# Conditioned transformer layer: two gated FFNs, differential attention and pooling branch

A Trainium2 kernel in Tile, and a series of changes to it. Each change is traced through the code, then its result is given.

The kernel runs one layer on 512 latent and 256 context tokens: a gated FFN, a differential-attention branch merged with a windowed-pooling branch, and a second gated FFN with a final norm. Nearly all large products split fp32 operands into a high and a low part and sum three TensorE matmuls into PSUM banks, which ScalarE and VectorE evacuate. `mods` holds nine blocks of eight modulation columns for two streams. `StartMods` fills blocks 0 and 1, and seven `Mod` objects fill blocks 2 to 8 during the first FFN, through a `pending` list that `between` pops between matmul groups. Tiles come from pools whose slots are shared by tag, and semaphores are derived from the order in which the code writes and reads each tile.

## The inputs

The reference program's inputs, by name, type and shape:

~~~text
x: float32 [1, 512, 1024]
c: float32 [1, 1024]
ctx: float32 [1, 256, 1024]
c_ctx: float32 [1024]
w_mod: float32 [1, 1024, 9216]
b_mod: float32 [1, 9216]
g_norm: float32 [1, 3, 1024]
w_ffn_gu: float32 [1, 2, 1024, 5632]
w_ffn_down: float32 [1, 2, 2816, 1024]
w_in: float32 [1, 1024, 5632]
lambda_q1: float32 [1, 64]
lambda_k1: float32 [1, 64]
lambda_q2: float32 [1, 64]
lambda_k2: float32 [1, 64]
g_subln: float32 [1, 128]
w_pool: float32 [1, 4, 128, 128]
pool_scale: float32 [1, 512]
w_branch_attn: float32 [1, 1024, 1024]
w_branch_pool: float32 [1, 512, 1024]
w_out: float32 [1, 1024, 1024]
g_final: float32 [1024]
~~~

## The kernel

This version passes the check below.

~~~python
from collections import deque
from contextlib import ExitStack
import numpy as np
import concourse.bass as bass
import concourse.tile as tile
from concourse import mybir
from concourse._compat import with_exitstack
F32 = mybir.dt.float32
F32R = mybir.dt.float32r
AF = mybir.ActivationFunctionType
ALU = mybir.AluOpType
AX = mybir.AxisListType
PSUM = bass.MemoryType.PSUM
P = 128
D = 1024
KT = D // P
SEQ = 512
CTX = 256
KEYS = SEQ + CTX
FF = 2816
NJ = FF // P
HEADS = 8
WINDOWS = (2, 4, 8, 16)
GRID_W = 64
EPS = 1e-6
OUT_SCALE = 0.8
CHUNKS = (4, 4, 4, 4, 2, 4)
PARTS = 4
FILL_0, FILL_A, FILL_B = 3.9, 2.6, 2.6
Q_COL, K_COL, V_COL, U_COL, G_COL = 0, 1024, 2048, 3072, 3584
V_W = U_COL - V_COL
def shape_constants():
    t = np.arange(SEQ)
    row, col = t // GRID_W, t % GRID_W
    half = 16
    freqs = np.float32(10000.0) ** (-np.arange(half, dtype=np.float32) / np.float32(half))
    cs = np.zeros((2, P, SEQ), np.float32)
    for d in range(P):
        pos = row if (d % 64) < 32 else col
        ang = pos.astype(np.float32) * freqs[d % 16]
        cs[0, d] = np.cos(ang)
        cs[1, d] = np.sin(ang) * np.float32(-1.0 if d % 32 < 16 else 1.0)
    edge = np.zeros((len(WINDOWS), 16), np.float32)
    for g, w in enumerate(WINDOWS):
        lo = np.clip(t - w // 2, 0, SEQ)
        hi = np.clip(t + w - w // 2, 0, SEQ)
        r = np.float32(w) / (hi - lo).astype(np.float32)
        edge[g] = np.concatenate([r[:8], r[-8:]])
    edge = np.ascontiguousarray(np.broadcast_to(edge, (P,) + edge.shape))
    return {"rope": np.ascontiguousarray(cs.transpose(1, 0, 2)), "edge": edge,
            "ident": np.eye(P, dtype=np.float32)}
class Filler:
    def __init__(self):
        self.queue = deque()
        self.debt = 0.0
    def add(self, gen):
        self.queue.append(gen)
    def run(self, us):
        us += self.debt
        while us > 0 and self.queue:
            try:
                us -= next(self.queue[0])
            except StopIteration:
                self.queue.popleft()
        self.debt = us if self.queue else 0.0
    def finish(self, gen):
        while gen in self.queue:
            for _ in self.queue[0]:
                pass
            self.queue.popleft()
        self.debt = 0.0
@with_exitstack
def tile_layer(ctx: ExitStack, tc: tile.TileContext, a: dict, out: bass.AP):
    nc = tc.nc
    pool = lambda name, stack=ctx, **kw: stack.enter_context(
        tc.tile_pool(name=name, reuse_waits="tile", **kw))
    cst = pool("cst", bufs=1)
    wts = pool("wts", bufs=4)
    tmp = pool("tmp", bufs=8)
    hp = pool("hp", bufs=1)
    xo = pool("xo", bufs=1)
    dr = ctx.enter_context(tc.tile_pool(name="dr", bufs=1, space=bass.MemoryType.DRAM))
    LAT, CX = 0, 1
    def f32(ap):
        return ap.bitcast(F32)
    def scratch(n=512):
        t = tmp.tile([P, 512], F32, name="tmp")
        return t[:, 0:n]
    def split(hi, lo, src, lo_engine=None):
        nc.scalar.activation(out=hi, in_=src, func=AF.Copy)
        (lo_engine or nc.vector).tensor_tensor(out=lo, in0=src, in1=f32(hi), op=ALU.subtract)
    def weights(src, lo_engine=None):
        _, k, n = src.shape
        raw = wts.tile([P, 1024], F32, name="w_raw", bufs=3)
        hi = wts.tile([P, 1024], F32R, name="w_hi")
        lo = wts.tile([P, 1024], F32R, name="w_lo")
        v = lambda t: t[:, 0:k * n].rearrange("p (k n) -> p k n", n=n)
        nc.sync.dma_start(out=v(raw), in_=src)
        split(hi[:, 0:k * n], lo[:, 0:k * n], raw[:, 0:k * n], lo_engine)
        return v(hi), v(lo)
    def mm3(outs, wh, wl, acts, start, stop):
        for o, (ah, al) in zip(outs, acts):
            nc.tensor.matmul(out=o, lhsT=wh, rhs=ah, start=start, stop=False)
            nc.tensor.matmul(out=o, lhsT=wh, rhs=al, start=False, stop=False)
        for o, (ah, al) in zip(outs, acts):
            nc.tensor.matmul(out=o, lhsT=wl, rhs=ah, start=False, stop=stop)
        return sum(o.shape[-1] for o in outs) * 3 / 2400.0
    ident = cst.tile([P, P], F32, name="ident")
    c_col, bm_col, gn_col, gf_col, pscale_col, sub_col, NV = 0, 16, 88, 112, 120, 124, 125
    vecs = cst.tile([P, NV], F32, name="vecs")
    nc.sync.dma_start(out=vecs, in_=a["vecs"])
    vec = lambda c: vecs[:, c:c + 1]
    ones = cst.tile([P, P], F32, name="ones")
    nc.vector.memset(ones, 1.0)
    mean_w = cst.tile([P, P], F32, name="mean_w")
    nc.vector.memset(mean_w, 1.0 / D)
    eps = cst.tile([P, 1], F32, name="eps")
    nc.vector.memset(eps, EPS)
    eps_o = cst.tile([P, 1], F32, name="eps_o")
    nc.vector.memset(eps_o, EPS * 2.0 ** -16)
    cond = cst.tile([P, KT, 32], F32, name="cond")
    nc.vector.memset(cond, 0.0)
    dummy = cst.tile([P, 1], F32, name="dummy")
    psum_stack = ExitStack()
    psum = {"ring": pool("ps_a", psum_stack, bufs=7, space=PSUM)}
    ps_m = pool("ps_m", psum_stack, bufs=1, space=PSUM)
    def bank(n=512):
        t = psum["ring"].tile([P, 512], F32, name="ps")
        return t[:, 0:n]
    def table(func, after):
        nc.scalar.activation(out=dummy, in_=after[:, 0:1], func=func, scale=0.0, bias=eps)
    table(AF.Silu, eps)
    for s in range(2):
        nc.scalar.activation(out=cond[:, :, s], in_=vecs[:, c_col + 8 * s:c_col + 8 * s + 8], func=AF.Silu)
    gsub = cst.tile([P, 1], F32, name="gsub")
    nc.vector.tensor_scalar(out=gsub, in0=vec(sub_col), scalar1=OUT_SCALE * 2.0 ** -8, scalar2=None, op0=ALU.mult)
    edge = cst.tile([P, 4, 16], F32, name="edge")
    nlam = cst.tile([P, 1], F32, name="nlam")
    def lambdas():
        lrow = scratch(256).rearrange("p (a b) -> p a b", b=64)
        nc.sync.dma_start(out=lrow, in_=a["lams"].broadcast_to([P, 4, 64]))
        lp = scratch(128).rearrange("p (a b) -> p a b", b=64)
        nc.vector.tensor_tensor(out=lp, in0=lrow[:, 0::2, :], in1=lrow[:, 1::2, :], op=ALU.mult)
        ls = cst.tile([P, 2], F32, name="ls")
        nc.vector.tensor_reduce(out=ls, in_=lp, axis=AX.X, op=ALU.add)
        nc.scalar.activation(out=ls, in_=ls, func=AF.Exp)
        nc.vector.tensor_tensor(out=nlam, in0=ls[:, 1:2], in1=ls[:, 0:1], op=ALU.subtract)
        nc.vector.tensor_scalar(out=nlam, in0=nlam, scalar1=-0.2, scalar2=None, op0=ALU.add)
    mods = cst.tile([P, 72, 2], F32, name="mods")
    half = cst.tile([P, 48], F32, name="half")
    nc.vector.memset(half, 0.0)
    nc.vector.memset(half[:, 16:32], 1.0)
    class StartMods:
        def __init__(self, part):
            self.part, self.tiles = part, {}
        def load(self, kt):
            wm = sw.tile([P, 2, 4, W0], F32, name="wm")
            nc.sync.dma_start(out=wm, in_=a["wm0"][self.part][:, kt:kt + 2].rearrange("p k h (l w) -> p k (h l) w", w=W0))
            for q in range(2):
                self.tiles[kt + q] = wm[:, q]
        def step(self, kt):
            if kt == 0:
                self.acc = ps_m.tile([P, 512], F32, name="acc")
            for j in range(4):
                nc.tensor.matmul(out=self.acc[32 * j:32 * j + 32, 0:W0], lhsT=cond[:, kt, :],
                                 rhs=self.tiles[kt][:, j, :], start=(kt == 0), stop=(kt == KT - 1))
        def finish(self):
            row = scratch(W0)
            nc.vector.tensor_copy(out=row, in_=self.acc[:, 0:W0])
            tp = bank(P)
            nc.tensor.transpose(out=tp, in_=row, identity=ident)
            b0 = 2 * self.part
            nc.vector.tensor_tensor(
                out=mods[:, 0:2 * KT].rearrange("p (h b) s -> p h b s", h=2)[:, :, b0:b0 + 2, :],
                in0=tp.rearrange("p (h l c) -> p h l c", h=2, l=2)[:, :, :, 0:2],
                in1=vecs[:, bm_col:bm_col + 2 * KT].rearrange("p (h b) -> p h b", h=2)[:, :, b0:b0 + 2]
                .unsqueeze(3).broadcast_to([P, 2, 2, 2]), op=ALU.add)
    class Mod:
        def __init__(self, i, pool_, streams, after=None):
            self.i, self.pool, self.streams, self.after = i, pool_, streams, after
        def step(self, kt):
            if kt % 2 == 0:
                self.wm = self.pool.tile([P, 2, D], F32, name="wm")
                if self.after is not None:
                    nc.gpsimd.tensor_copy(out=self.wm[:, 0, 0:1], in_=self.after)
                nc.gpsimd.dma_start(out=self.wm, in_=a["wm"][self.i - 2, kt // 2])
            if kt == 0:
                self.acc = [self.pool.tile([P, D], F32, name="macc", bufs=3) for _ in self.streams]
            for s, acc in zip(self.streams, self.acc):
                wm, c = self.wm[:, kt % 2], cond[:, kt, s:s + 1]
                if kt:
                    nc.vector.scalar_tensor_tensor(out=acc, in0=wm, scalar=c, in1=acc, op0=ALU.mult, op1=ALU.add)
                else:
                    nc.vector.tensor_scalar(out=acc, in0=wm, scalar1=c, scalar2=None, op0=ALU.mult)
        def total(self):
            n, w = len(self.streams), D // 4
            ps = ps_m.tile([P, 512], F32, name="acc")[:, 0:w]
            for j in range(4):
                for s in range(n):
                    nc.tensor.matmul(out=ps[32 * j:32 * j + 32, :], lhsT=half[:, 16 - 16 * s:48 - 16 * s],
                                     rhs=self.acc[s][:, j * w:(j + 1) * w], start=(s == 0), stop=(s == n - 1))
            self.row = scratch(w)
            nc.scalar.activation(out=self.row, in_=ps, func=AF.Copy)
        def finish(self):
            n = len(self.streams)
            tp = bank(8 * n)
            for c in range(2):
                nc.tensor.matmul(out=tp[:, 4 * n * c:4 * n * (c + 1)], lhsT=self.row[:, c * P:(c + 1) * P],
                                 rhs=ident[:, 0::32 // n], start=True, stop=True)
            b = 8 * self.i
            nc.vector.tensor_tensor(
                out=mods[:, b:b + 8, 0:n].rearrange("p (l c) s -> p l c s", c=2),
                in0=tp.rearrange("p (c l s) -> p l c s", c=2, s=n),
                in1=vecs[:, bm_col + b:bm_col + b + 8].rearrange("p (l c) -> p l c", c=2).unsqueeze(3)
                .broadcast_to([P, 4, 2, n]), op=ALU.add)
    def mod(i, kt, s):
        return mods[:, 8 * i + kt, s:s + 1]
    def scale_vec(i, norm, kts=range(KT), ns=2):
        n = len(kts)
        t = mods[:, 8 * i + kts[0]:8 * i + kts[0] + n, 0:ns]
        g = vecs[:, gn_col + 8 * norm + kts[0]:gn_col + 8 * norm + kts[0] + n]
        nc.vector.scalar_tensor_tensor(out=t, in0=t, scalar=1.0, in1=g.unsqueeze(2).broadcast_to([P, n, ns]),
                                       op0=ALU.add, op1=ALU.mult)
    def gate_vec(i, ns=2):
        t = mods[:, 8 * i:8 * i + 8, 0:ns]
        nc.vector.tensor_scalar(out=t, in0=t, scalar1=0.5, scalar2=None, op0=ALU.mult)
    def square_acc(acc, x, first):
        if first:
            nc.scalar.activation(out=acc, in_=x, func=AF.Square)
        else:
            sq = scratch(x.shape[-1])
            nc.scalar.activation(out=sq, in_=x, func=AF.Square)
            nc.vector.tensor_tensor(out=acc, in0=acc, in1=sq, op=ALU.add)
    def spread(cols):
        n = cols.shape[-1]
        o = bank(n * P)
        for t in range(n):
            nc.tensor.transpose(out=o[:, t * P:(t + 1) * P], in_=cols[:, t:t + 1].broadcast_to([P, P]), identity=ident)
        return o
    def norm_rows(acc):
        n = acc.shape[-1]
        m = bank(n)
        nc.tensor.matmul(out=m, lhsT=mean_w, rhs=acc, start=True, stop=True)
        r = scratch(n)
        nc.scalar.activation(out=r, in_=m, func=AF.Sqrt, bias=eps)
        nc.vector.reciprocal(out=r, in_=r)
        return r
    def norm_apply(x, r, scale, shift, hi, lo, use_pool):
        t = scratch(x.shape[-1])
        nc.vector.scalar_tensor_tensor(out=t, in0=x, scalar=scale, in1=r, op0=ALU.mult, op1=ALU.mult)
        if use_pool:
            nc.scalar.activation(out=t, in_=t, func=AF.Identity, bias=shift)
            split(hi, lo, t, nc.gpsimd)
        else:
            nc.scalar.activation(out=hi, in_=t, func=AF.Identity, bias=shift)
            nc.vector.scalar_tensor_tensor(out=lo, in0=t, scalar=shift, in1=f32(hi), op0=ALU.add, op1=ALU.subtract)
    class Norm:
        def __init__(self, acc, xs, x0, s, scale_i, shift_i, h):
            self.acc, self.xs, self.x0, self.s, self.scale_i, self.shift_i, self.h = acc, xs, x0, s, scale_i, shift_i, h
        def stats(self):
            self.r = norm_rows(self.acc)
        def apply(self, kts, use_pool=True):
            x0, n, s = self.x0, self.acc.shape[-1], self.s
            for kt in kts:
                norm_apply(self.xs[kt][:, x0:x0 + n], self.r, mod(self.scale_i, kt, s), mod(self.shift_i, kt, s),
                           self.h[kt][:, 0, x0:x0 + n], self.h[kt][:, 1, x0:x0 + n], use_pool)
        def inserts(self, first):
            r = {first: self.stats}
            later = KT - 1 - first
            for q in range(later):
                kts = range(KT * q // later, KT * (q + 1) // later)
                r[first + 1 + q] = lambda kts=kts: self.apply(kts)
            return r
    hl = [hp.tile([P, 2, SEQ], F32R, name=f"hl{k}") for k in range(KT)]
    def stream_tile():
        t = xo.tile([P, KT, SEQ], F32, name="xo")
        return t, [t[:, k, :] for k in range(KT)]
    xl_all, xl = stream_tile()
    hctx_stack = ExitStack()
    hcp = pool("hcp", hctx_stack, bufs=1, side="right")
    HCW = CTX + 8
    hc_new = lambda: [hcp.tile([P, 2, HCW], F32R, name=f"hc{k}")[:, :, 0:CTX] for k in range(KT)]
    hc = hc_new()
    def h_act(h, kt, t0, t1):
        return h[kt][:, 0, t0:t1], h[kt][:, 1, t0:t1]
    class Hidden:
        def __init__(self, w_gu, j, apool, streams):
            self.w_gu, self.j, self.apool, self.streams = w_gu, j, apool, streams
            self.w = [None, None]
            self.ps = [None, None]
        def prepare(self, part):
            self.w[part] = weights(self.w_gu[part * NJ + self.j, 0])
        def products(self, part, kts, which=None):
            if self.w[part] is None:
                self.prepare(part)
            if self.ps[part] is None:
                self.ps[part] = [bank(n) for _, _, n in self.streams]
            wh, wl = self.w[part]
            idx = range(len(self.streams)) if which is None else which
            us = 0
            for kt in kts:
                us += mm3([self.ps[part][i] for i in idx], wh[:, kt, :], wl[:, kt, :],
                          [h_act(self.streams[i][0], kt, self.streams[i][1], self.streams[i][1] + self.streams[i][2])
                           for i in idx], kt == 0, kt == KT - 1)
            return us
        def close(self):
            total = sum(n for _, _, n in self.streams)
            self.hi = self.apool.tile([P, total], F32R, name="act_hi")
            self.lo = self.apool.tile([P, total], F32R, name="act_lo")
            off = 0
            for i, (_, _, n) in enumerate(self.streams):
                g = scratch(n)
                nc.scalar.activation(out=g, in_=self.ps[0][i], func=AF.Silu)
                nc.vector.tensor_tensor(out=g, in0=g, in1=self.ps[1][i], op=ALU.mult)
                split(self.hi[:, off:off + n], self.lo[:, off:off + n], g)
                off += n
            return self
        def all(self, between=None):
            self.products(0, range(KT))
            if between:
                between()
            self.products(1, range(KT))
            return self.close()
    no_after = lambda *_: None
    def ffn_down(w_down, j0, acts, spans, after=no_after, held=None, lo_engine=None):
        n = len(acts)
        held = {} if held is None else held
        for i in range(KT):
            i0 = i - i % 2
            if i0 not in held:
                held[i0] = weights(w_down[i0 // 2, 0, :, j0:j0 + n], lo_engine)
            wh, wl = held[i0]
            ws = slice((i - i0) * P, (i - i0 + 1) * P)
            outs = [bank(s[1]) for s in spans]
            for k in range(n):
                mm3(outs, wh[:, k, ws], wl[:, k, ws],
                    [(acts[k].hi[:, o:o + m], acts[k].lo[:, o:o + m]) for o, m, *_ in spans],
                    k == 0, k == n - 1)
            for po, (o, m, xs, x0, gate_i, s) in zip(outs, spans):
                xa = xs[i][:, x0:x0 + m]
                nc.vector.scalar_tensor_tensor(out=xa, in0=po, scalar=mod(gate_i, i, s), in1=xa,
                                               op0=ALU.mult, op1=ALU.add)
                after(i, s, x0, xa)
            yield i
    def run(gen, inserts=None):
        for i in gen:
            if inserts and i in inserts:
                inserts[i]()
    def ffn_chunks(w_gu, w_dn, apool, streams, spans, first, between, last):
        j, prev = 0, None
        for ci, nj in enumerate(CHUNKS):
            acts = []
            for jj in range(nj):
                acts.append(first.pop(0) if first else Hidden(w_gu, j + jj, apool, streams).all(between))
                if between:
                    between(ci, jj)
                if prev and (jj == nj - 1 if ci == len(CHUNKS) - 1 else jj == 0):
                    run(ffn_down(w_dn, *prev, spans), between and {i: between for i in (1, 3, 5)})
            prev = (j, acts)
            j += nj
        last(*prev)
    class Stats:
        def __init__(self):
            self.acc = {}
        def __call__(self, i, s, x0, xa):
            if i == 0:
                self.acc[s, x0] = scratch(xa.shape[-1])
            square_acc(self.acc[s, x0], xa, i == 0)
    ffn_stack = ExitStack()
    xcp = pool("xcp", ffn_stack, bufs=1)
    xc_all = xcp.tile([P, KT, CTX], F32, name="xc")
    xc = [xc_all[:, k, :] for k in range(KT)]
    start_stack = ExitStack()
    sp = pool("sp", start_stack, bufs=4)
    W0 = D // (2 * PARTS)
    sw = pool("sw", start_stack, bufs=3 * PARTS)
    nc.sync.dma_start(out=xc_all, in_=a["cT"])
    for hf in range(2):
        ks = slice(4 * hf, 4 * hf + 4)
        nc.sync.dma_start(out=xl_all[:, ks], in_=a["xT"][:, ks])
    nc.scalar.dma_start(out=ident, in_=a["ident"])
    first_groups = [StartMods(p) for p in range(PARTS)]
    for kt in range(0, KT, 2):
        first_groups[0].load(kt)
    ssq = cst.tile([P, 6], F32, name="ssq")
    ss = bank(6)
    sqs = {}
    for s, xs, n in ((CX, xc, CTX), (LAT, xl, SEQ)):
        acc = sp.tile([P, n], F32, name=f"sq{s}", bufs=1)
        for kt in range(KT):
            if kt == 0:
                nc.scalar.activation(out=acc, in_=xs[kt], func=AF.Square)
            else:
                sq = sp.tile([P, SEQ], F32, name="sq")[:, 0:n]
                nc.scalar.activation(out=sq, in_=xs[kt], func=AF.Square)
                nc.vector.tensor_tensor(out=acc, in0=acc, in1=sq, op=ALU.add)
        for t in range(n // P):
            i = 2 * (1 - s) + t
            nc.tensor.matmul(out=ss[:, i:i + 1], lhsT=acc[:, t * P:(t + 1) * P], rhs=mean_w[:, 0:1], start=True, stop=True)
    nc.scalar.activation(out=ssq, in_=ss, func=AF.Sqrt, bias=eps)
    nc.vector.reciprocal(out=ssq, in_=ssq)
    rs = {}
    for s, i0, n in ((CX, 0, 2), (LAT, 2, 4)):
        rs[s] = scratch(n * P)
        nc.scalar.activation(out=rs[s], in_=spread(ssq[:, i0:i0 + n]), func=AF.Copy)
    w_gu1, w_dn1 = a["gu"][0], a["dn"][0]
    both = [(hl, 0, SEQ), (hc, 0, CTX)]
    KP = KT // PARTS
    first = [Hidden(w_gu1, j, None, both) for j in range(2)]
    early = [(first[0], 0), (first[0], 1), (first[1], 0)]
    for kt in range(KT):
        first_groups[0].step(kt)
    first_groups[0].finish()
    for p in range(PARTS):
        kts = range(p * KP, (p + 1) * KP)
        if p < len(early):
            early[p][0].prepare(early[p][1])
        if p + 1 < PARTS:
            for kt in range(0, KT, 2):
                first_groups[p + 1].load(kt)
        scale_vec(1, 0, kts)
        for kt in kts:
            for s, xs, h in ((CX, xc, hc), (LAT, xl, hl)):
                norm_apply(xs[kt], rs[s], mod(1, kt, s), mod(0, kt, s), h[kt][:, 0, :], h[kt][:, 1, :], False)
        pieces = [(u, kt) for n, u in enumerate(early) if n <= p for kt in (range((p + 1) * KP) if n == p else kts)]
        pieces.sort(key=lambda q: q[1])
        if p + 1 < PARTS:
            g = first_groups[p + 1]
            for kt in range(KT):
                for (h_, part), k in pieces[len(pieces) * kt // KT:len(pieces) * (kt + 1) // KT]:
                    h_.products(part, [k])
                g.step(kt)
            g.finish()
        else:
            for (h_, part), k in pieces:
                h_.products(part, [k])
    start_stack.close()
    modp = pool("modp", ffn_stack, bufs=2)
    actp = pool("actp", ffn_stack, bufs=7)
    for h_ in first:
        h_.apool = actp
    first[0].close()
    first[1].products(1, range(KT))
    first[1].close()
    pending = []
    for i in range(2, 9):
        m = Mod(i, modp, (LAT, CX) if i < 5 else (LAT,), hl[KT - 1][:, 0, 0:1].bitcast(F32) if i == 2 else None)
        for kts in (((0,), (1, 2), (3,), (4,), (5, 6), (7,)) if i == 2 else ((0, 1), (2, 3), (4, 5), (6, 7))):
            pending.append([lambda m=m, kt=kt: m.step(kt) for kt in kts])
        pending += [[m.total], [m.finish]]
    def between(ci=None, jj=None):
        for f in pending.pop(0) if pending else ():
            f()
        if (ci, jj) == (1, 0):
            gate_vec(2)
        if (ci, jj) == (len(CHUNKS) - 1, 0):
            assert not pending
            scale_vec(4, 1)
            scale_vec(7, 2, ns=1)
            gate_vec(8, 1)
            nc.sync.dma_start(out=edge, in_=a["edge"])
            lambdas()
    def last1(j0, acts):
        nonlocal hl, hc
        hl = [hp.tile([P, 2, SEQ], F32R, name=f"hl{k}") for k in range(KT)]
        hc = hc_new()
        st, held = Stats(), {}
        run(ffn_down(w_dn1, j0, acts, [(SEQ, CTX, xc, 0, 2, CX)], st, held, nc.gpsimd), {1: lambda: table(AF.Sqrt, st.acc[CX, 0])})
        run(ffn_down(w_dn1, j0, acts, [(0, 256, xl, 0, 2, LAT)], st, held),
            Norm(st.acc[CX, 0], xc, 0, CX, 4, 3, hc).inserts(1))
        run(ffn_down(w_dn1, j0, acts, [(256, 256, xl, 256, 2, LAT)], st, held),
            Norm(st.acc[LAT, 0], xl, 0, LAT, 4, 3, hl).inserts(1))
        return Norm(st.acc[LAT, 256], xl, 256, LAT, 4, 3, hl)
    norm_last = []
    ffn_chunks(w_gu1, w_dn1, actp, both, [(0, SEQ, xl, 0, 2, LAT), (SEQ, CTX, xc, 0, 2, CX)],
               first, between, lambda *p: norm_last.append(last1(*p)))
    x_dram = dr.tile([KT, P, SEQ], F32, name="x_dram")
    psum_stack.close()
    ffn_stack.close()
    psum_att = ExitStack()
    psum["ring"] = pool("ps_b", psum_att, bufs=4, space=PSUM)
    ps_s = pool("ps_s", psum_att, bufs=2, space=PSUM)
    att = ExitStack()
    rp = pool("rp", att, bufs=1)
    vp = pool("vp", att, bufs=12)
    qp = pool("qp", att, bufs=2)
    ep = pool("ep", att, bufs=4)
    pp = pool("pp", att, bufs=1)
    sm = pool("sm", att, bufs=4)
    rope = rp.tile([P, 2, SEQ], F32, name="rope")
    nc.sync.dma_start(out=rope, in_=a["rope"])
    swap = [(i + 16) % 32 for i in range(32)]
    top, bot = slice(0, 64), slice(64, 128)
    def in_unit(col):
        return a["wi"][col // P - (V_W // P if col >= U_COL else 0), 0]
    def projection(col, streams, done, lo_engine=None):
        wh, wl = weights(in_unit(col), lo_engine)
        outs = []
        for h, t0, n in streams:
            o = bank(n)
            outs.append(o)
            for kt in range(KT):
                us = mm3([o], wh[:, kt, :], wl[:, kt, :], [h_act(h, kt, t0, t0 + n)], kt == 0, kt == KT - 1)
                if kt == KT - 1:
                    done(len(outs) - 1, o)
                yield us
    def rotate(src, eng):
        sh = scratch()
        nc.vector.stream_shuffle(sh, src, swap)
        eng.tensor_tensor(out=sh, in0=sh, in1=rope[:, 1, :], op=ALU.mult)
        t = scratch()
        nc.vector.tensor_tensor(out=t, in0=src, in1=rope[:, 0, :], op=ALU.mult)
        eng.tensor_tensor(out=t, in0=t, in1=sh, op=ALU.add)
        return t
    qk, v = {}, {}
    def keys(hd):
        k = qp.tile([P, 2, KEYS], F32R, name="k")
        qk.setdefault(hd, {})["k"] = k
        off = nc.gpsimd if hd else nc.vector
        def done(i, o):
            sl = slice(0, CTX) if i == 0 else slice(CTX, KEYS)
            t, eng = (o, nc.vector) if i == 0 else (rotate(o, off), off)
            split(k[top, 0, sl], k[bot, 0, sl], t[top], eng)
            split(k[bot, 1, sl], k[top, 1, sl], t[bot], eng)
        yield from projection(K_COL + hd * P, [(hc, 0, CTX), (hl, 0, SEQ)], done, off)
    def queries(hd):
        q = qp.tile([P, 2, SEQ], F32R, name="q")
        ql = qp.tile([P, SEQ], F32R, name="ql")
        qk.setdefault(hd, {}).update(q=q, ql=ql)
        off = nc.gpsimd if hd else nc.vector
        def done(i, o):
            t = rotate(o, off)
            nc.vector.tensor_scalar(out=t, in0=t, scalar1=0.125, scalar2=None, op0=ALU.mult)
            for c, own, other in ((0, top, bot), (1, bot, top)):
                split(q[own, c, :], ql[own, :], t[own], off)
                nc.scalar.activation(out=q[other, c, :], in_=t[own], func=AF.Copy)
        yield from projection(Q_COL + hd * P, [(hl, 0, SEQ)], done, off)
    def values(quarter):
        parts = [weights(a["wv"][quarter, i], nc.gpsimd if quarter else nc.vector) for i in range(2)]
        v[quarter] = []
        for t in range(6):
            h, t0 = (hc, t * P) if t < 2 else (hl, (t - 2) * P)
            o = bank(256)
            for kt in range(KT):
                hh, hlo = h_act(h, kt, t0, t0 + P)
                vh, vl = (w[:, kt % 4, :] for w in parts[kt // 4])
                nc.tensor.matmul(out=o, lhsT=hh, rhs=vh, start=(kt == 0), stop=False)
                nc.tensor.matmul(out=o, lhsT=hh, rhs=vl, start=False, stop=False)
                nc.tensor.matmul(out=o, lhsT=hlo, rhs=vh, start=False, stop=(kt == KT - 1))
                if kt == KT - 1:
                    vh = vp.tile([P, 256], F32R, name="v_hi")
                    vl = vp.tile([P, 256], F32R, name="v_lo")
                    split(vh, vl, o)
                    v[quarter].append((vh, vl))
                if kt % 2:
                    yield 0.65
    v0 = values(0)
    for _ in range(8):
        next(v0)
    norm_last[0].stats()
    for kt in range(KT):
        next(v0)
        norm_last[0].apply([kt])
    nc.sync.dma_start(out=x_dram.rearrange("k p t -> p k t"), in_=xl_all)
    table(AF.Exp, norm_last[0].r)
    _, o_raw = stream_tile()
    def part_of(gen, n):
        for _ in range(n):
            yield next(gen)
    fill = Filler()
    for g in (v0, keys(0), queries(0)):
        for _ in g:
            pass
    need = {}
    for hd in range(1, HEADS):
        for g in (keys(hd), queries(hd)):
            fill.add(g)
            need[hd] = g
        if hd % 2:
            vg = values((hd + 1) // 2) if hd + 1 < HEADS else None
        if vg:
            fill.add(part_of(vg, 12))
    u_ps = {}
    us = []
    PAD = 8
    def pool_windows(g, u):
        w = WINDOWS[g]
        cur, ln, step = u, SEQ + 2 * PAD, 1
        while step < w:
            nxt = hcp.tile([P, SEQ + 2 * PAD], F32, name=f"hc{4 + (g % 2) * 2 + (0 if step in (1, 4) else 1)}")
            nc.gpsimd.tensor_tensor(out=nxt[:, 0:ln - step], in0=cur[:, 0:ln - step], in1=cur[:, step:ln], op=ALU.add)
            cur, ln, step = nxt, ln - step, 2 * step
        b0 = PAD - w // 2
        for c0, e0 in ((0, 0), (SEQ - 8, 8)):
            cs_ = slice(b0 + c0, b0 + c0 + 8)
            nc.vector.tensor_tensor(out=cur[:, cs_], in0=cur[:, cs_], in1=edge[:, g, e0:e0 + 8], op=ALU.mult)
        u = u[:, PAD:PAD + SEQ]
        nc.vector.scalar_tensor_tensor(out=u, in0=cur[:, b0:b0 + SEQ], scalar=1.0 / w, in1=u,
                                       op0=ALU.mult, op1=ALU.subtract)
        return u
    def u_proj(g):
        def done(i, o):
            u = hcp.tile([P, SEQ + 2 * PAD], F32, name=f"hc{g}")
            nc.vector.memset(u[:, 0:PAD], 0.0)
            nc.vector.memset(u[:, PAD + SEQ:], 0.0)
            nc.scalar.activation(out=u[:, PAD:PAD + SEQ], in_=o, func=AF.Copy)
            us.append(pool_windows(g, u))
        yield from projection(U_COL + g * P, [(hl, 0, SEQ)], done, nc.gpsimd)
    def scores(hd, qi):
        q, ql, k = qk[hd]["q"], qk[hd]["ql"], qk[hd]["k"]
        qs = slice(qi * P, (qi + 1) * P)
        st = sm.tile([P, 8], F32, name="st")
        e = []
        for c, own in ((0, top), (1, bot)):
            s = ps_s.tile([P, 2, 512], F32, name="sc")
            for n in range(2):
                ks = slice(n * 384, (n + 1) * 384)
                nc.tensor.matmul(out=s[:, n, 0:384], lhsT=q[:, c, qs], rhs=k[:, c, ks], start=True, stop=False)
                nc.tensor.matmul(out=s[:, n, 0:384], lhsT=ql[own, qs], rhs=k[own, c, ks], start=False, stop=True)
            s = s[:, :, 0:384]
            mx = st[:, c:c + 1]
            nc.vector.tensor_reduce(out=mx, in_=s, axis=AX.XY, op=ALU.max, negate=True)
            ec = ep.tile([P, 2, 384], F32, name="e")
            nc.scalar.activation(out=ec, in_=s, func=AF.Exp, bias=mx, accum_out=st[:, 2 + c:3 + c])
            e.append(ec)
        nc.vector.reciprocal(out=st[:, 4:6], in_=st[:, 2:4])
        nc.vector.tensor_tensor(out=st[:, 6:7], in0=st[:, 5:6], in1=nlam, op=ALU.mult)
        nc.scalar.activation(out=e[1], in_=e[1], func=AF.Copy, scale=st[:, 6:7])
        nc.vector.scalar_tensor_tensor(out=e[0], in0=e[0], scalar=st[:, 4:5], in1=e[1], op0=ALU.mult, op1=ALU.add)
        return e[0].rearrange("p a b -> p (a b)")
    pt = {}
    def flip(hd, qi, prob):
        if qi % 2 == 0:
            for n, kk in (("a", 4), ("b", 2)):
                pt[n] = (pp.tile([P, kk, 256], F32R, name=f"p{n}_hi"), pp.tile([P, kk, 256], F32R, name=f"p{n}_lo"))
        c0 = (qi % 2) * P
        for n, k0, kk in (("a", 0, 4), ("b", 4, 2)):
            tp = bank(kk * P)
            for j in range(kk):
                nc.tensor.transpose(out=tp[:, j * P:(j + 1) * P], in_=prob[:, (k0 + j) * P:(k0 + j + 1) * P],
                                    identity=ident)
            hi, lo = (t[:, :, c0:c0 + P] for t in pt[n])
            split(hi, lo, tp.rearrange("p (k q) -> p k q", q=P))
    def attend(hd, half):
        ve = (hd % 2) * P
        o = bank(256)
        for t in range(6):
            vh, vl = v[hd // 2][t]
            ph, pl = pt["a"] if t < 4 else pt["b"]
            mm3([o], vh[:, ve:ve + P], vl[:, ve:ve + P], [(ph[:, t % 4, :], pl[:, t % 4, :])], t == 0, t == 5)
        nc.vector.tensor_scalar(out=o_raw[hd][:, half * 256:(half + 1) * 256], in0=o, scalar1=2.0 ** 66,
                                scalar2=-2.0 ** 66, op0=ALU.min, op1=ALU.max)
    osum = cst.tile([P, HEADS, 4], F32, name="osum")
    def head_squares(hd):
        sq = scratch()
        nc.scalar.activation(out=sq, in_=o_raw[hd], func=AF.Square, scale=2.0 ** -8)
        ss = bank(4)
        for t in range(4):
            nc.tensor.matmul(out=ss[:, t:t + 1], lhsT=sq[:, t * P:(t + 1) * P], rhs=ones[:, 0:1], start=True, stop=True)
        nc.vector.tensor_copy(out=osum[:, hd, :], in_=ss)
    def head_scale(h0, h1):
        ss = osum[:, h0:h1, :]
        r = cst.tile([P, HEADS, 4], F32, name="orms")[:, 0:h1 - h0, :]
        nc.scalar.activation(out=r, in_=ss, func=AF.Sqrt, scale=1.0 / P, bias=eps_o)
        nc.vector.reciprocal(out=r, in_=r)
        nc.vector.scalar_tensor_tensor(out=ss, in0=ss, scalar=2.0 ** 112, in1=r, op0=ALU.is_lt, op1=ALU.mult)
    def head_norm(hd):
        o = o_raw[hd]
        nc.vector.scalar_tensor_tensor(out=o, in0=o, scalar=gsub, in1=spread(osum[:, hd, :]), op0=ALU.mult, op1=ALU.mult)
    prev = None
    fill.run(FILL_0)
    for hd in range(HEADS):
        if hd:
            fill.finish(need[hd])
        if hd == HEADS - 1:
            for g in range(4):
                fill.add(u_proj(g))
        for qi in range(4):
            prob = scores(hd, qi)
            fill.run(FILL_A)
            if prev:
                flip(*prev)
                fill.run(FILL_B)
                if prev[1] % 2:
                    attend(prev[0], prev[1] // 2)
            if hd and qi == 1:
                head_squares(hd - 1)
            if hd == HEADS - 1 and qi == 3:
                head_scale(0, HEADS - 1)
            prev = (hd, qi, prob)
    while fill.queue:
        fill.run(100)
    flip(*prev)
    def mm_group(wsrc, acts):
        wh, wl = weights(wsrc)
        o = bank()
        k = len(acts)
        for kt in range(k):
            mm3([o], wh[:, kt, :], wl[:, kt, :], [acts[kt]], kt == 0, kt == k - 1)
        return o
    def gates(i, dst):
        hact = [h_act(hl, kt, 0, SEQ) for kt in range(KT)]
        for b in range(2):
            nc.scalar.activation(out=dst[b], in_=mm_group(in_unit(G_COL + b * D + i * P), hact), func=AF.Sigmoid)
        return dst
    sig = {0: gates(0, [scratch(), scratch()])}
    attend(HEADS - 1, 1)
    for hd in range(HEADS - 1):
        head_norm(hd)
    att.close()
    psum_att.close()
    psum["ring"] = pool("ps_c", bufs=8, space=PSUM)
    br = ExitStack()
    def pair(n, p=None):
        p = p or yp
        return p.tile([P, SEQ], F32R, name=f"{n}_hi"), p.tile([P, SEQ], F32R, name=f"{n}_lo")
    yp4 = pool("yp4", br, bufs=1)
    pin = []
    for g in range(4):
        t = pair(f"y{4 + g}", yp4)
        split(*t, us[g])
        pin.append(t)
    hctx_stack.close()
    op = pool("op", br, bufs=1)
    yp = pool("yp", br, bufs=1)
    sgp = pool("sgp", br, bufs=3)
    head_squares(HEADS - 1)
    head_scale(HEADS - 1, HEADS)
    oh = [(op.tile([P, SEQ], F32R, name=f"o_hi{k}"), op.tile([P, SEQ], F32R, name=f"o_lo{k}")) for k in range(HEADS)]
    new_sig = lambda: [sgp.tile([P, SEQ], F32, name=f"sg{b}") for b in range(2)]
    sig[1] = gates(1, new_sig())
    head_norm(HEADS - 1)
    for k in range(HEADS):
        split(*oh[k], o_raw[k])
    wph, wpl = weights(a["wpool"])
    po = []
    for g in range(4):
        o = bank()
        mm3([o], wph[:, g, :], wpl[:, g, :], [pin[g]], True, True)
        t = scratch()
        nc.vector.tensor_scalar(out=t, in0=o, scalar1=vec(pscale_col + g), scalar2=None, op0=ALU.mult)
        po.append(pair(f"po{g}"))
        split(*po[g], t)
    sig[2] = gates(2, new_sig())
    xl_all, xl = stream_tile()
    nc.sync.dma_start(out=xl_all, in_=x_dram.rearrange("k p t -> p k t"))
    ys = []
    for i in range(KT):
        sa, sp_ = sig.pop(i)
        p_ps = mm_group(a["wp"][i, 0], po)
        nc.vector.tensor_tensor(out=sp_, in0=sp_, in1=p_ps, op=ALU.mult)
        a_ps = mm_group(a["wa"][i, 0], oh)
        nc.vector.tensor_tensor(out=sa, in0=sa, in1=a_ps, op=ALU.mult)
        nc.vector.tensor_tensor(out=sa, in0=sa, in1=sp_, op=ALU.add)
        ys.append(pair(f"y{i}", yp4 if i >= 4 else yp))
        split(*ys[i], sa)
        if i + 3 < KT:
            sig[i + 3] = gates(i + 3, new_sig())
    hl = [hp.tile([P, 2, SEQ], F32R, name=f"hl{k}") for k in range(KT)]
    st = Stats()
    def merge_out(t0):
        for i in range(KT):
            wh, wl = weights(a["wo"][i, 0], nc.gpsimd if i % 2 else nc.vector)
            o = bank(256)
            for kt in range(KT):
                mm3([o], wh[:, kt, :], wl[:, kt, :], [tuple(y[:, t0:t0 + 256] for y in ys[kt])], kt == 0, kt == KT - 1)
            xa = xl[i][:, t0:t0 + 256]
            nc.vector.scalar_tensor_tensor(out=xa, in0=o, scalar=mod(5, i, LAT), in1=xa, op0=ALU.mult, op1=ALU.add)
            st(i, LAT, t0, xa)
            yield i
    run(merge_out(0), {4: lambda: table(AF.Sqrt, st.acc[LAT, 0])})
    run(merge_out(256), Norm(st.acc[LAT, 0], xl, 0, LAT, 7, 6, hl).inserts(0))
    br.close()
    ap2 = pool("ap2", bufs=8)
    fp = pool("fp", bufs=2)
    w_gu2, w_dn2 = a["gu"][1], a["dn"][1]
    lat = [(hl, 0, SEQ)]
    first = [Hidden(w_gu2, j, ap2, [(hl, 0, 256), (hl, 256, 256)]) for j in range(2)]
    norm_last = Norm(st.acc[LAT, 256], xl, 256, LAT, 7, 6, hl)
    first[0].products(0, range(KT), [0])
    norm_last.stats()
    first[0].products(1, range(KT), [0])
    norm_last.apply(range(KT))
    first[1].products(0, range(KT), [0])
    table(AF.Silu, norm_last.r)
    for h_, part in ((first[0], 0), (first[0], 1)):
        h_.products(part, range(KT), [1])
    first[0].close()
    first[1].products(0, range(KT), [1])
    first[1].products(1, range(KT))
    first[1].close()
    class Final:
        def __init__(self, t0, st):
            self.t0, self.st, self.xg, self.tp = t0, st, {}, {}
        def __call__(self, i, s, x0, xa):
            self.st(i, s, x0, xa)
            xg = fp.tile([P, 256], F32, name=f"xg{i}")
            nc.vector.tensor_scalar(out=xg, in0=xa, scalar1=vec(gf_col + i), scalar2=None, op0=ALU.mult)
            self.xg[i] = xg
        def flip(self, i):
            for tt in range(2):
                if i % 4 == 0:
                    self.tp[tt, i // 4] = bank()
                nc.tensor.transpose(out=self.tp[tt, i // 4][:, (i % 4) * P:(i % 4 + 1) * P],
                                    in_=self.xg[i][:, tt * P:(tt + 1) * P], identity=ident)
        def scale(self):
            acc = self.st.acc[LAT, self.t0]
            m = bank(2)
            for tt in range(2):
                nc.tensor.matmul(out=m[:, tt:tt + 1], lhsT=acc[:, tt * P:(tt + 1) * P], rhs=mean_w[:, 0:1],
                                 start=True, stop=True)
            r = fp.tile([P, 2], F32, name="fr")
            nc.scalar.activation(out=r, in_=m, func=AF.Sqrt, bias=eps)
            nc.vector.reciprocal(out=r, in_=r)
            for hf in range(2):
                for tt in range(2):
                    res = fp.tile([P, 512], F32, name=f"res{hf}{tt}")
                    if tt:
                        nc.scalar.activation(out=res, in_=self.tp[tt, hf], func=AF.Copy, scale=r[:, tt:tt + 1])
                    else:
                        nc.vector.tensor_scalar(out=res, in0=self.tp[tt, hf], scalar1=r[:, tt:tt + 1], scalar2=None,
                                                op0=ALU.mult)
                    tok = self.t0 + tt * P
                    (nc.scalar if tt else nc.sync).dma_start(out=out[tok:tok + P, hf * 512:(hf + 1) * 512], in_=res)
    def last2(j0, acts):
        st, held = Stats(), {}
        f = [Final(0, st), Final(256, st)]
        run(ffn_down(w_dn2, j0, acts, [(0, 256, xl, 0, 8, LAT)], f[0], held),
            {i: (lambda i=i: (f[0].flip(i - 1), i == 1 and table(AF.Sqrt, st.acc[LAT, 0]))) for i in range(1, KT)})
        steps = {i: (lambda i=i: f[1].flip(i - 1)) for i in range(3, KT)}
        steps[0] = lambda: (f[0].flip(KT - 1), f[0].scale())
        steps[2] = lambda: (f[1].flip(0), f[1].flip(1))
        run(ffn_down(w_dn2, j0, acts, [(256, 256, xl, 256, 8, LAT)], f[1], held), steps)
        f[1].flip(KT - 1)
        f[1].scale()
    ffn_chunks(w_gu2, w_dn2, ap2, lat, [(0, SEQ, xl, 0, 8, LAT)], first, None, last2)
def lay_out(v):
    def units(w, k, n):
        r, c = w.shape
        return w.reshape(r // (k * P), k, P, c // n, n).transpose(3, 0, 2, 1, 4)
    def rows(t):
        return t.reshape(-1, P)
    w_mod, w_in = v["w_mod"][0], v["w_in"][0]
    w0 = D // PARTS
    vecs = [v["c"][0], v["c_ctx"], v["b_mod"][0], v["g_norm"][0], v["g_final"], v["pool_scale"][0], v["g_subln"][0]]
    r = {
        "xT": v["x"][0].T.reshape(KT, P, SEQ).transpose(1, 0, 2),
        "cT": v["ctx"][0].T.reshape(KT, P, CTX).transpose(1, 0, 2),
        "vecs": np.concatenate([rows(t) for t in vecs]).T,
        "lams": np.stack([v[n][0] for n in ("lambda_q1", "lambda_k1", "lambda_q2", "lambda_k2")])[None],
        "wm0": w_mod[:, 0:2 * D].reshape(KT, P, 2, PARTS, w0).transpose(3, 1, 0, 2, 4),
        "wm": units(w_mod[:, 2 * D:], 2, D),
        "gu": np.stack([units(w, KT, P) for w in v["w_ffn_gu"][0]]),
        "dn": np.stack([units(w, NJ, 2 * P) for w in v["w_ffn_down"][0]]),
        "wi": units(np.concatenate([w_in[:, :V_COL], w_in[:, U_COL:]], axis=1), KT, P),
        "wv": units(w_in[:, V_COL:U_COL], 4, 2 * P),
        "wa": units(v["w_branch_attn"][0], KT, P),
        "wp": units(v["w_branch_pool"][0], 4, P),
        "wo": units(v["w_out"][0], KT, P),
        "wpool": v["w_pool"][0].transpose(1, 0, 2),
    }
    r.update(shape_constants())
    return {n: np.ascontiguousarray(t) for n, t in r.items()}
def kernel(**inputs):
    import concourse.bacc as bacc
    from concourse.bass_utils import run_bass_kernel_spmd
    nc = bacc.Bacc("TRN2", target_bir_lowering=False, num_devices=1)
    arrays = lay_out({n: np.asarray(t) for n, t in inputs.items()})
    aps = {n: nc.dram_tensor(f"in_{n}", v.shape, mybir.dt.from_np(v.dtype), kind="ExternalInput").ap()
           for n, v in arrays.items()}
    out = nc.dram_tensor("out", (1, SEQ, D), F32, kind="ExternalOutput").ap()
    with tile.TileContext(nc, schedule_with_timeline_sim=True) as tc:
        tile_layer(tc, aps, out[0])
    r = run_bass_kernel_spmd(nc, [{f"in_{n}": v for n, v in arrays.items()}], core_ids=[0])
    return r.results[0]["out"]
~~~

## The check

Each version is built for the chip and then run in the instruction-level simulator with its race detector on. The run must end, and the outputs must be finite and agree with the reference within bounds. A version can fail by a data race (a PSUM bank conflict among them), a semaphore race, a deadlock, NaN or inf, wrong values, a read of memory that it has not written, or a refusal by the build. The simulator fills memory that was never written with NaN and refuses most reads of bytes that still belong to an earlier tile. Tile gives a tile its slot at its first write; tiles of one tag take their slots in the order in which the code first writes them, while other ready work may be reordered; a deadlock over slots is found when the kernel is built.

## Change 1, to the kernel above

~~~diff
--- before.py
+++ after.py
@@ -355,7 +355,7 @@
                 if between:
                     between(ci, jj)
                 if prev and (jj == nj - 1 if ci == len(CHUNKS) - 1 else jj == 0):
-                    run(ffn_down(w_dn, *prev, spans), between and {i: between for i in (1, 3, 5)})
+                    run(ffn_down(w_dn, *prev, spans), between and {2: between, 5: between})
             prev = (j, acts)
             j += nj
         last(*prev)
@@ -445,12 +445,13 @@
     pending = []
     for i in range(2, 9):
         m = Mod(i, modp, (LAT, CX) if i < 5 else (LAT,), hl[KT - 1][:, 0, 0:1].bitcast(F32) if i == 2 else None)
-        for kts in (((0,), (1, 2), (3,), (4,), (5, 6), (7,)) if i == 2 else ((0, 1), (2, 3), (4, 5), (6, 7))):
-            pending.append([lambda m=m, kt=kt: m.step(kt) for kt in kts])
-        pending += [[m.total], [m.finish]]
+        pending += [(m.step, kt) for kt in range(KT)] + [(m.total,), (m.finish,)]
+    early_done = lambda: len(pending) <= 60
     def between(ci=None, jj=None):
-        for f in pending.pop(0) if pending else ():
-            f()
+        for _ in range(2 if early_done() or jj == 1 or ci == 1 else 1):
+            if pending:
+                f, *arg = pending.pop(0)
+                f(*arg)
         if (ci, jj) == (1, 0):
             gate_vec(2)
         if (ci, jj) == (len(CHUNKS) - 1, 0):
~~~

The change queues each `Mod` step, `total` and `finish` as its own `pending` entry, has `between` pop one or two entries per call, and calls it after blocks 2 and 5 of `ffn_down`. Two things are to be checked: whether the first `Mod`'s `finish` is popped before `gate_vec(2)` runs at `(1, 0)`, and whether `pending` is empty at the assert in the last chunk.

`pending` starts with 7 × 10 = 70 entries: eight steps, `total` and `finish` per `Mod`. `(0, 0)` pops one and `(0, 1)` two. Then `jj` = 2 and 3 each bring one call from `Hidden.all` and one from `ffn_chunks`, four single pops, which leaves 63. In chunk 1 the call from `Hidden.all` pops one, and `(1, 0)` pops two because `ci == 1`. That makes 10, so `total` and `finish` of the first `Mod` run inside `between(1, 0)`, above its `gate_vec(2)`. This `Mod` has two streams and writes `mods[:, b:b + 8, 0:n]` with `n` = 2, exactly what `gate_vec(2)` reads.

Sixty entries remain, `early_done()` is true, and 30 calls of two pops are needed. Chunk 1 still has two inserts and six calls, and chunks 2 and 3 have ten calls each: 28. The two calls at `jj` = 0 of chunk 4 take the last four entries, so `assert not pending` at `(5, 0)` holds.

Each of these pairs is two steps on one `wm` tile, or `total` with `finish`, so `self.row` is read in the call that wrote it.

Verdict: it passes the check.

Result: the version passed the check.

## Change 2, on top of change 1

~~~diff
--- before.py
+++ after.py
@@ -457,8 +457,8 @@
         if (ci, jj) == (len(CHUNKS) - 1, 0):
             assert not pending
             scale_vec(4, 1)
-            scale_vec(7, 2, ns=1)
-            gate_vec(8, 1)
+            scale_vec(7, 2)
+            gate_vec(8)
             nc.sync.dma_start(out=edge, in_=a["edge"])
             lambdas()
     def last1(j0, acts):
~~~

The change drops the one-stream arguments, so `scale_vec(7, 2)` and `gate_vec(8)` now process both stream columns of `mods`. Two things are to be checked: whether every `mods` element those two calls read has been written by a `Mod.finish` beforehand, and whether the LAT column that later `mod(7, ...)` and `mod(8, ...)` reads use keeps its earlier values.

`Mod.finish` writes `mods[:, b:b + 8, 0:n]`, where `n` is the number of streams. The loop builds each object with `(LAT, CX) if i < 5 else (LAT,)`, so the objects for 7 and 8 have `n` = 1 and write column 0 only, in rows 56 to 63 and 64 to 71. `StartMods.finish` covers rows 0 to 15.

At `(5, 0)` `pending` is empty, so every `finish` has been issued. `scale_vec(4, 1)` comes first and reads block 4, whose `Mod` has two streams. Then `scale_vec(7, 2)` takes the default `ns=2`: `t` is `mods[:, 56:64, 0:2]`, 16 elements per partition, of which the 8 in column 1 were never written. Its `scalar_tensor_tensor` reads them through `in0=t`. `gate_vec(8)` has the same fault in rows 64 to 71, one call later.

Both operations are elementwise, so column 0 keeps its values, and the later `mod(7, ...)` and `mod(8, ...)` reads pass `LAT`, column 0. A chip would not be harmed; the rule against reading unwritten memory is broken at `scale_vec(7, 2)`.

Verdict: it reads memory that it has not written, or goes out of bounds.

Result: the version read memory that it had not written, or went out of bounds.

~~~text
RuntimeError: Attempt to read data for sbuf tensor mods_99 (id: 17) accessed memory that's partially uninitialized
~~~

## Change 3, on top of change 1

~~~diff
--- before.py
+++ after.py
@@ -147,9 +147,6 @@
         nc.vector.tensor_tensor(out=nlam, in0=ls[:, 1:2], in1=ls[:, 0:1], op=ALU.subtract)
         nc.vector.tensor_scalar(out=nlam, in0=nlam, scalar1=-0.2, scalar2=None, op0=ALU.add)
     mods = cst.tile([P, 72, 2], F32, name="mods")
-    half = cst.tile([P, 48], F32, name="half")
-    nc.vector.memset(half, 0.0)
-    nc.vector.memset(half[:, 16:32], 1.0)
     class StartMods:
         def __init__(self, part):
             self.part, self.tiles = part, {}
@@ -192,27 +189,25 @@
                     nc.vector.scalar_tensor_tensor(out=acc, in0=wm, scalar=c, in1=acc, op0=ALU.mult, op1=ALU.add)
                 else:
                     nc.vector.tensor_scalar(out=acc, in0=wm, scalar1=c, scalar2=None, op0=ALU.mult)
-        def total(self):
+        def finish(self):
             n, w = len(self.streams), D // 4
-            ps = ps_m.tile([P, 512], F32, name="acc")[:, 0:w]
-            for j in range(4):
-                for s in range(n):
-                    nc.tensor.matmul(out=ps[32 * j:32 * j + 32, :], lhsT=half[:, 16 - 16 * s:48 - 16 * s],
-                                     rhs=self.acc[s][:, j * w:(j + 1) * w], start=(s == 0), stop=(s == n - 1))
-            self.row = scratch(w)
-            nc.scalar.activation(out=self.row, in_=ps, func=AF.Copy)
-        def finish(self):
-            n = len(self.streams)
-            tp = bank(8 * n)
-            for c in range(2):
-                nc.tensor.matmul(out=tp[:, 4 * n * c:4 * n * (c + 1)], lhsT=self.row[:, c * P:(c + 1) * P],
-                                 rhs=ident[:, 0::32 // n], start=True, stop=True)
-            b = 8 * self.i
-            nc.vector.tensor_tensor(
-                out=mods[:, b:b + 8, 0:n].rearrange("p (l c) s -> p l c s", c=2),
-                in0=tp.rearrange("p (c l s) -> p l c s", c=2, s=n),
-                in1=vecs[:, bm_col + b:bm_col + b + 8].rearrange("p (l c) -> p l c", c=2).unsqueeze(3)
-                .broadcast_to([P, 4, 2, n]), op=ALU.add)
+            ps = ps_m.tile([P, 512], F32, name="acc")[:, 0:n * w]
+            for s in range(n):
+                for j in range(4):
+                    nc.tensor.matmul(out=ps[32 * j:32 * j + 32, s * w:(s + 1) * w], lhsT=ones[:, 0:32],
+                                     rhs=self.acc[s][:, j * w:(j + 1) * w], start=True, stop=True)
+            row = scratch(n * w)
+            nc.scalar.activation(out=row, in_=ps, func=AF.Copy)
+            tp = bank(n * 8)
+            for c in range(2 * n):
+                nc.tensor.matmul(out=tp[:, 4 * c:4 * c + 4], lhsT=row[:, c * P:(c + 1) * P], rhs=ident[:, 0::32],
+                                 start=True, stop=True)
+            b = slice(8 * self.i, 8 * self.i + 8)
+            for s in range(n):
+                nc.vector.tensor_tensor(
+                    out=mods[:, b, s].rearrange("p (l c) -> p l c", c=2),
+                    in0=tp[:, 8 * s:8 * s + 8].rearrange("p (c l) -> p l c", c=2),
+                    in1=vecs[:, bm_col:][:, b].rearrange("p (l c) -> p l c", c=2), op=ALU.add)
     def mod(i, kt, s):
         return mods[:, 8 * i + kt, s:s + 1]
     def scale_vec(i, norm, kts=range(KT), ns=2):
@@ -355,7 +350,7 @@
                 if between:
                     between(ci, jj)
                 if prev and (jj == nj - 1 if ci == len(CHUNKS) - 1 else jj == 0):
-                    run(ffn_down(w_dn, *prev, spans), between and {2: between, 5: between})
+                    run(ffn_down(w_dn, *prev, spans))
             prev = (j, acts)
             j += nj
         last(*prev)
@@ -445,10 +440,9 @@
     pending = []
     for i in range(2, 9):
         m = Mod(i, modp, (LAT, CX) if i < 5 else (LAT,), hl[KT - 1][:, 0, 0:1].bitcast(F32) if i == 2 else None)
-        pending += [(m.step, kt) for kt in range(KT)] + [(m.total,), (m.finish,)]
-    early_done = lambda: len(pending) <= 60
+        pending += [(m.step, kt) for kt in range(KT)] + [(m.finish,)]
     def between(ci=None, jj=None):
-        for _ in range(2 if early_done() or jj == 1 or ci == 1 else 1):
+        for _ in range(2 if ci is None or ci or jj == 1 else 1):
             if pending:
                 f, *arg = pending.pop(0)
                 f(*arg)
~~~

The change merges `Mod.total` into `finish`, gives each stream its own columns of `ps` summed through `ones`, drops `half`, removes the `ffn_down` inserts and re-paces `between`. Two things are to be checked: whether `finish` puts each stream's sums at the right `mods` elements with all `start=True` matmuls sharing a bank, and whether the pops complete block 2 before `gate_vec(2)` and empty `pending` by the assert.

For stream `s` and strip `j`, `ones[:, 0:32]` sums `acc[s]` columns 256j to 256j+255 into partitions 32j to 32j+31, columns 256s to 256s+255. Two streams fill 512 columns, one bank. The Trainium skill's PSUM page states that `first_mm` clears written-bits, not data; every matmul here is a complete group on its own partitions and columns, so stream 0's sums survive stream 1's start. `ident[:, 0::32]` picks rows 0, 32, 64 and 96, so `tp` column 4c+l holds strip l, half c mod 2, stream c // 2. The slice `tp[:, 8 * s:8 * s + 8]`, read as `(c l)`, lands at `mods` row 8i+2l+c: the right element.

`pending` holds 7 × 9 = 63 entries. Chunk 0 pops 1, 2, 2, 1, 2, 1 = 9, exactly the first `Mod` through `finish`, before chunk 1 reaches `gate_vec(2)`.

From chunk 1 each `jj` has two calls of two pops. Chunks 1 to 3 take 48 of the remaining 54, and the first three calls of chunk 4 take the last six. The assert at `(5, 0)` sees an empty list.

Verdict: it passes the check.

Result: the version passed the check.

## Change 4, on top of change 1

~~~diff
--- before.py
+++ after.py
@@ -448,7 +448,7 @@
         pending += [(m.step, kt) for kt in range(KT)] + [(m.total,), (m.finish,)]
     early_done = lambda: len(pending) <= 60
     def between(ci=None, jj=None):
-        for _ in range(2 if early_done() or jj == 1 or ci == 1 else 1):
+        for _ in range(2 if early_done() or jj == 1 else 1):
             if pending:
                 f, *arg = pending.pop(0)
                 f(*arg)
~~~

The change removes `ci == 1` from the condition under which `between` pops two `pending` entries instead of one. Two things are to be checked: whether the first `Mod`'s `finish` has written its block of `mods` before `gate_vec(2)` reads it at `(1, 0)`, and whether the remaining pops empty `pending` before the assert in the last chunk.

The first `Mod` owns the first ten of 70 entries, and its `finish` is the tenth. `early_done()` needs 60 or fewer left. `(0, 0)` pops one, `(0, 1)` two, and the four calls of `jj` = 2 and 3 pop one each: 63 left. In chunk 1 the call from `Hidden.all` pops one: 62 left. At `(1, 0)` `early_done()` is false and `jj` is 0, so one entry goes, the ninth, `total`. `finish` stays queued with 61 left.

The same call then runs `gate_vec(2)`, which reads `mods[:, 16:24, 0:2]`. `StartMods.finish` wrote rows 0 to 15; rows 16 to 23 belong to the queued `finish`. All 16 elements per partition are read unwritten. The `finish` comes only at the insert after block 2 of the following `ffn_down`, so blocks 0 to 2 would also use garbage gates and the late write would undo the halving.

The second place holds. That insert leaves 60, two pops per call follow, and the list empties at the insert after block 2 of the run in chunk 4, before `(5, 0)`. The early read in `gate_vec(2)` decides.

Verdict: it reads memory that it has not written, or goes out of bounds.

Result: the version read memory that it had not written, or went out of bounds.

~~~text
RuntimeError: Attempt to read data for sbuf tensor mods_99 (id: 17) accessed memory that's uninitialized
~~~

## Change 5, on top of change 1

~~~diff
--- before.py
+++ after.py
@@ -355,7 +355,7 @@
                 if between:
                     between(ci, jj)
                 if prev and (jj == nj - 1 if ci == len(CHUNKS) - 1 else jj == 0):
-                    run(ffn_down(w_dn, *prev, spans), between and {2: between, 5: between})
+                    run(ffn_down(w_dn, *prev, spans), between and {i: between for i in (1, 3, 5)})
             prev = (j, acts)
             j += nj
         last(*prev)
~~~

The change calls `between` after blocks 1, 3 and 5 of each `ffn_down` run in the first FFN's `ffn_chunks`, instead of after blocks 2 and 5. Two things are to be checked: whether each `Mod`'s `finish` still precedes the reads of its `mods` block, and whether the `macc`, `wm` and `row` slots are released in an order that lets the interleaved first writes proceed.

`ffn_down` runs only when `prev` is set, first after `between(1, 0)`. The calls before that pop 1, 2, 1, 1, 1, 1 in chunk 0, then 1 and 2 in chunk 1: ten entries, ending with the first `Mod`'s `finish`, above `gate_vec(2)` in the same call. Sixty entries are left and each call pops two. Chunk 1 has three inserts and six calls left (42 remain), chunk 2 has eleven calls (20 remain), and the tenth call of chunk 3 pops the last pair. Blocks 4, 7 and 8 are read at `(5, 0)`, after that.

Entries keep their order, so a `Mod`'s `total` always precedes the next `Mod`'s step 0. `macc` has three slots: the second `Mod`'s second accumulator takes the slot of the first `Mod`'s first, whose last readers are that `total`'s matmuls. Each later accumulator likewise follows the `total` of the tile three before it.

After the tenth entry every pair is steps 2k and 2k+1, or `total` and `finish`. A `wm` tile is thus written and last read in one call, against two slots, and `self.row` leaves its `tmp` slot in the call that filled it.

Verdict: it passes the check.

Result: the version passed the check.

## Change 6, on top of change 3

~~~diff
--- before.py
+++ after.py
@@ -451,8 +451,8 @@
         if (ci, jj) == (len(CHUNKS) - 1, 0):
             assert not pending
             scale_vec(4, 1)
-            scale_vec(7, 2, ns=1)
-            gate_vec(8, 1)
+            scale_vec(7, 2)
+            gate_vec(8)
             nc.sync.dma_start(out=edge, in_=a["edge"])
             lambdas()
     def last1(j0, acts):
~~~

The change calls `scale_vec(7, 2)` and `gate_vec(8)` with their default of two streams instead of one. Two things are to be checked: whether the merged `Mod.finish` has written both stream columns of `mods` for blocks 7 and 8 before these calls read them, and whether the LAT column still receives the same scale and gate values for the second FFN.

The merged `finish` writes `mods[:, b, s]` for `s in range(n)`, with `n = len(self.streams)`. Objects with `i` from 5 to 8 are built with `(LAT,)`, so `n` is 1 and only `s` = 0 is written. For block 7 that is column 0 of rows 56 to 63, for block 8 column 0 of rows 64 to 71. `StartMods.finish` fills rows 0 to 15.

The last of the 63 entries are popped during chunk 4, so nothing is pending at `(5, 0)`. There `scale_vec(4, 1)` reads block 4, both of whose columns were written. `scale_vec(7, 2)` follows with `ns=2` and reads `mods[:, 56:64, 0:2]` as `in0`. Eight of its 16 elements per partition, those of column 1, have had no write. `gate_vec(8)` repeats the fault on the next line, after this first read.

The LAT column is computed element by element, so its scale and gate are unchanged, and `Norm(..., LAT, 7, 6, hl)` and the spans ending `8, LAT` read only that column. A chip's output would not suffer; the simulator's rule is broken when `scale_vec(7, 2)` reads column 1.

Verdict: it reads memory that it has not written, or goes out of bounds.

Result: the version read memory that it had not written, or went out of bounds.

~~~text
RuntimeError: Attempt to read data for sbuf tensor mods_99 (id: 17) accessed memory that's partially uninitialized
~~~
